# A change to a kernel

A Trainium2 kernel in raw Bass. Each change is traced through the code before it is run; then its result is given, and at the end why.

## The inputs

From the reference program:

~~~python
D_MODEL = 1024
BATCH = 1
SEQ = 512
DEPTH = 1
SSM_CH = 16
D_SSM = 512
SSM_GROUPS = D_SSM // SSM_CH
SSM_STATE = 64
N_HEADS = 8
HEAD_DIM = 64
D_ATTN = N_HEADS * HEAD_DIM
D_MIX = D_SSM + D_ATTN
IDX_HEADS = 8
IDX_DIM = 64
TOPK_MAX = 256
Q_BLOCK = 128
D_FF = 2816
CONV_W = 3
ROPE_THETA = 10000.0
EPS = 1e-6
D_IN_PROJ = D_SSM + 3 * D_ATTN + IDX_HEADS * IDX_DIM + IDX_DIM + IDX_HEADS
kernel_name = "hymba_s5_dsa_convffn_adaln"
~~~

The reference program's inputs, by name, type and shape:

~~~text
x: float32 [1, 512, 1024]
c: float32 [1, 1024]
positions: int32 [1, 512]
w_ada: float32 [1, 1024, 6144]
b_ada: float32 [1, 6144]
norm_mix: float32 [1, 1024]
w_in: float32 [1, 1024, 2632]
ssm_log_dt: float32 [1, 32]
ssm_a_re: float32 [1, 32, 64]
ssm_a_im: float32 [1, 32, 64]
ssm_b_re: float32 [1, 32, 64, 16]
ssm_b_im: float32 [1, 32, 64, 16]
ssm_c_re: float32 [1, 32, 16, 64]
ssm_c_im: float32 [1, 32, 16, 64]
ssm_d: float32 [1, 512]
ssm_w_glu: float32 [1, 512, 512]
ssm_b_glu: float32 [1, 512]
q_norm: float32 [1, 64]
k_norm: float32 [1, 64]
out_norm_ssm: float32 [1, 512]
out_norm_attn: float32 [1, 512]
w_out: float32 [1, 1024, 1024]
norm_ffn: float32 [1, 1024]
w_up: float32 [1, 1024, 5632]
conv_w: float32 [1, 3, 5632]
conv_b: float32 [1, 5632]
w_down: float32 [1, 2816, 1024]
~~~

## The kernel

This version passes the check below. Parts that the changes do not touch are left out, as marked.

~~~python
import math
from contextlib import ExitStack
import numpy as np
import concourse.bass as bass
from concourse import mybir
F32 = mybir.dt.float32
F32R = mybir.dt.float32r
I32 = mybir.dt.int32
ALU = mybir.AluOpType
ACT = mybir.ActivationFunctionType
AX = mybir.AxisListType.X
P = 128
SEQ, D_MODEL = 512, 1024
TT, KD = SEQ // P, D_MODEL // P
HEADS, HD = 8, 64
HALF = HD // 2
CH, GROUPS, STATE = 16, 32, 64
GP = GROUPS // 2
GH = GP // 2
NG = 2 * GH
CHUNK = 8
NCH = SEQ // CHUNK
TOPK = min(256, SEQ // 4)
D_FF, CONV_W = 2816, 3
FT = D_FF // P
UPS = FT // 2
EPS = 1e-6
ARENA = 26024
UNIT = 2048
TAIL = HD + HEADS
ATT_SCALE = 1.0 / math.sqrt(HD)
WI_SCALE = HEADS ** -0.5 * HD ** -0.5
MAGIC = 12582912.0
RSQRT_GUESS = 1597463007.0
TAKEN = -3.4028234663852886e38
FUTURE = -3.0e38
MASK = -1.0e30
def parts(x, bits, n):
    out = []
    for _ in range(n - 1):
        e = math.frexp(x)[1] - bits
        out.append(math.ldexp(float(round(math.ldexp(x, -e))), e))
        x -= out[-1]
    return out + [float(np.float32(x))]
TWO_PI = parts(2 * math.pi, 8, 4)
LN2 = parts(math.log(2.0), 12, 2)
U_TAIL, U_QI, U_U, U_K, U_Q, U_V, U_GLU, U_OUT = 0, 1, 3, 5, 7, 9, 11, 12
U_UP = U_OUT + 4
U_DOWN = U_UP + 2 * UPS
UNITS = U_DOWN + FT // 2
COLS = {U_U: 0, U_Q: 512, U_K: 1024, U_V: 1536, U_QI: 2048}
ATT_UNITS = TT * HEADS
# ... lines 53 to 55 left out
MIX_ORDER = (4, 5, 6, 7, 0, 1, 2, 3)
LOGITS = 3
def layer(nc, x, c, positions, w_ada, b_ada, norm_mix, w_in, ssm_log_dt, ssm_a_re, ssm_a_im, ssm_b_re,
          ssm_b_im, ssm_c_re, ssm_c_im, ssm_d, ssm_w_glu, ssm_b_glu, q_norm, k_norm, out_norm_ssm,
          out_norm_attn, w_out, norm_ffn, w_up, conv_w, conv_b, w_down, inv_freq, out):
    u_dram = nc.dram_tensor("u_dram", (SEQ, 512), F32, kind="Internal").ap()
    y_dram = nc.dram_tensor("y_dram", (SEQ, 512), F32, kind="Internal").ap()
    lag_dram = nc.dram_tensor("lag_dram", (CH, GROUPS, 2 * CHUNK - 1, CH), F32, kind="Internal").ap()
    with ExitStack() as ctx:
        def sb(name, shape, dt=F32, stack=ctx):
            return stack.enter_context(nc.sbuf_tensor(name, shape, dt))
        def sem(name):
            return ctx.enter_context(nc.semaphore(name))
        bank = [ctx.enter_context(nc.psum_tensor(f"bank{i}", [P, 512], F32)) for i in range(8)]
# ... lines 70 to 90 left out
        def cut(a, *shape):
            n = math.prod(shape)
            assert a + n <= ARENA
            v = arena[:, a:a + n]
            names = "abcd"[:len(shape)]
            if len(shape) == 1:
                return v
            return v.rearrange(f"p ({' '.join(names)}) -> p {' '.join(names)}",
                               **{k: s for k, s in zip(names, shape)})
        KEYS = [P * (t + 1) for t in range(TT)]
        KEYS_AT = [sum(KEYS[:t]) for t in range(TT)]
# ... lines 102 to 104 left out
        pre, rot = cut(12800, TT, 512), cut(14848, TT, 512)
# ... lines 106 to 125 left out
        prob, prob_t = cut(14336, 2, 512), cut(15360, 2, 512)
# ... lines 127 to 140 left out
        c_rows = xh[:, 0:2, :].rearrange("p t n -> p (t n)")[:, 0:1024].rearrange(
            "p (r a q n) -> p r a q n", r=2, a=4, q=2)
# ... lines 143 to 186 left out
        S = {n: sem(n) for n in (
# ... lines 188 to 206 left out
        def unit_view(buf, n, *shape):
            k, m = shape
            return buf[:, n % 2, 0:k * m].rearrange("p (k m) -> p k m", k=k)
        def source_of_v(E, link, half, scratch):
            gs = slice(GH * half, GH * (half + 1))
            vt, t1 = s5_vt[half], scratch.rearrange("p (g j h) -> p g j h", g=GH, j=CHUNK)
            br, bi = (s5_bb[:, i, gs].unsqueeze(2).broadcast_to([P, GH, CHUNK, CH]) for i in range(2))
            pr, pi = (power_back[:, i, :, gs].rearrange("p j g -> p g j").unsqueeze(3).broadcast_to(
                [P, GH, CHUNK, CH]) for i in range(2))
            E.tensor_tensor(vt[:, 0], br, pr, ALU.mult)
            link(E.tensor_tensor(t1, bi, pi, ALU.mult))
            link(E.tensor_tensor(vt[:, 0], vt[:, 0], t1, ALU.subtract))
            E.tensor_tensor(vt[:, 1], br, pi, ALU.mult)
            link(E.tensor_tensor(t1, bi, pr, ALU.mult))
            E.tensor_tensor(vt[:, 1], vt[:, 1], t1, ALU.add).then_inc(S["vt_ready"], 1)
        block = ctx.enter_context(nc.Block())
        @block.sync
        def _(sp):
            def load(dst, src, s):
                sp.dma_start(dst, src).then_inc(S[s], 16)
            def unit(n, dst, src):
                if n >= 2:
                    sp.wait_ge(S["lo_ready"], n - 1)
                sp.dma_start(dst, src).then_inc(S[f"raw_loaded{n % 2}"], 16)
# ... lines 231 to 263 left out
            unit(U_TAIL, unit_view(w_raw, U_TAIL, KD, TAIL), w_in_k[:, :, 2560:2560 + TAIL])
            def later_ada(first, last):
                for n in range(first, last):
                    if n < 2:
                        sp.wait_ge(S["mod_ready"], 1)
                        dst = ada_next[n]
                    elif n < 6:
                        sp.wait_ge(*((S["y_attn_ready"], TT) if n < 4 else (S["ada_used"], n - 1)))
                        dst = ada_late[n % 2]
                    else:
                        sp.wait_ge(S["ada_used"], 6)
                        sp.wait_ge(S["mix_t"], KD)
                        dst = gate2_w[n - 6]
                    a = 2048 + 512 * n
                    load(dst, wa[:, :, a:a + 512], f"ada_next_loaded{n % 2}")
            pieces = {U_QI: (0, 1), U_QI + 1: (1, 2)}
            for n0 in (U_QI, U_U, U_K, U_Q, U_V):
# ... lines 281 to 290 left out
                if n0 == U_K:
                    for t in range(TT):
                        sp.wait_ge(S["proj_read"], 4 + t + 1)
                        sp.dma_start(u_dram[t * P:(t + 1) * P, :], v_tok[:, t, :]).then_inc(S["u_stored"], 16)
            unit(U_GLU, unit_view(w_raw, U_GLU, 4, 512), ssm_w_glu[0].rearrange("(k p) n -> p k n", p=P))
            w_out_k = w_out[0].rearrange("(k p) n -> p k n", p=P)
            for n in range(2):
                unit(U_OUT + n, unit_view(w_raw, U_OUT + n, KD, 256), w_out_k[:, :, 256 * n:256 * n + 256])
            sp.wait_ge(S["c_t"], 1)
            sp.wait_ge(S["u_stored"], 16 * TT)
            load(chunk_rows, u_dram.rearrange("(c i) n -> c (i n)", i=CHUNK), "u_loaded")
# ... lines 302 to 350 left out
        def raw_count(n):
            total = 0
            for i in range(n % 2, n + 1, 2):
                total += 2 if i >= U_UP else 1
            return 16 * total
        @block.gpsimd
        def _(pool):
            G = nc.gpsimd
            chain = [0]
            def link(ins):
                chain[0] += 1
                ins.then_inc(S["pool_chain"], 1)
                pool.wait_ge(S["pool_chain"], chain[0])
            def lo(slot, width=UNIT):
                nc.gpsimd.tensor_tensor(w_lo[:, slot, 0:width], w_raw[:, slot, 0:width],
                                        w_hi[:, slot, 0:width].bitcast(F32), ALU.subtract).then_inc(S["lo_ready"], 1)
# ... lines 367 to 381 left out
            def future(t):
                pool.wait_ge(S["relu_used"], HEADS * t)
                diag = score[t][:, t * P:(t + 1) * P]
                nc.gpsimd.affine_select(out=diag, in_=diag, compare_op=ALU.is_ge, fill=FUTURE, base=0,
                                        pattern=[[-1, P]], channel_multiplier=1).then_inc(S["future_set"], 1)
# ... lines 387 to 430 left out
            def sum_squares(m):
                pool.wait_ge(S["ss_h_ready"], m + 1)
                if m == 1:
                    link(G.tensor_tensor(h_sq_sum, h_sq[:, 0], h_sq[:, 1], ALU.add))
                elif m > 1:
                    ins = G.tensor_tensor(h_sq_sum, h_sq_sum, h_sq[:, m], ALU.add)
                    if m < KD - 3:
                        link(ins)
                    else:
                        ins.then_inc(S["sq_summed"], 1)
            for n in range(U_UP + 2):
                pool.wait_ge(S["hi_ready"], n + 1)
                lo(n % 2, KD * TAIL if n == U_TAIL else UNIT)
                if U_OUT + 2 <= n < U_UP + 1:
                    sum_squares(2 * (n - U_OUT - 2))
                    sum_squares(2 * (n - U_OUT - 2) + 1)
                if n == U_K:
                    for t in range(1, TT):
                        future(t)
                if U_Q <= n <= U_V:
                    for i in (2 * (n - U_Q), 2 * (n - U_Q) + 1):
                        turn_step(2 ** i)
                if n == U_OUT:
                    pool.wait_ge(S["turned_ready"], 13)
                    for half in range(2):
                        weigh_lags(half)
                    pool.wait_ge(S["lags_stored"], 32)
                    pool.wait_ge(S["vt_ready"], 1)
                    source_of_v(G, link, 1, up32[:].rearrange("p a n -> p (a n)"))
            with pool.Fori(2, 2 * UPS + 10, 2) as j:
                for i in range(2):
                    pool.wait_ge(S["hi_ready"], j + (U_UP + i + 1))
# ... lines 463 to 466 left out
        def _(act):
            chain = [0]
            def link(ins):
                chain[0] += 1
                ins.then_inc(S["act_chain"], 1)
                act.wait_ge(S["act_chain"], chain[0])
            def hi(n, width=UNIT):
                act.wait_ge(S[f"raw_loaded{n % 2}"], raw_count(n))
                if n >= 2:
                    act.wait_ge(S["weights_used"], n - 1)
                nc.scalar.activation(w_hi[:, n % 2, 0:width], w_raw[:, n % 2, 0:width], ACT.Copy
                                     ).then_inc(S["hi_ready"], 1)
            act.wait_ge(S["c_loaded"], 16)
# ... lines 480 to 494 left out
            hi(U_QI)
            act.wait_ge(S["mod1_ready"], 1)
            for k in range(KD):
                act.wait_ge(S["x_t_ready"], k + 1)
                if k >= 2:
                    act.wait_ge(S["act_in_ready"], k - 1)
                nc.scalar.activation(up32[:, k % 2, :], bank[k % 4][:], ACT.Identity, scale=scale1[:, k:k + 1],
                                     bias=shift1[:, k:k + 1]).then_inc(S["x_t_read"], 1)
            def results(nth, n_last, dst, width=512, before=None):
                for t in range(TT):
                    if t < TT - 1:
                        act.wait_ge(S["proj_ready"], 3 * nth + t + 1)
                    else:
                        act.wait_ge(S["weights_used"], n_last + 1)
                    if before is not None:
                        before(t)
                    nc.scalar.activation(dst[:, t, 0:width], bank[t][:, 0:width], ACT.Copy).then_inc(S["proj_read"], 1)
            turned = [0]
            def turned_read(dst):
                for t in range(TT):
                    act.wait_ge(S["turned_ready"], turned[0] + 1)
                    nc.scalar.activation(dst[:, :, t * P:(t + 1) * P],
                                         bank[4 + turned[0] % 2][:].rearrange("p (g t) -> p g t", g=4), ACT.Copy
                                         ).then_inc(S["turned_read"], 1)
                    turned[0] += 1
            def squares(which):
                for t in range(TT):
                    n = 4 * which + t
                    act.wait_ge(S["proj_read"], 4 * (2 + which) + t + 1)
                    if n >= 2:
                        act.wait_ge(S["sq_used"], n - 1)
                    nc.scalar.activation(up32[:, n % 2, :], pre[:, t, :], ACT.Square).then_inc(S["ss_qk_ready"], 1)
            act.wait_ge(S["weights_used"], U_TAIL + 1)
            nc.scalar.activation(tail_t, bank[6][0:TAIL, :], ACT.Copy).then_inc(S["tail_read"], 1)
            hi(U_QI + 1)
            hi(U_U)
            act.wait_ge(S["tail_t"], 1)
            nc.scalar.activation(ki_w, bank[5][:, 0:TT * TAIL].rearrange("p (t n) -> p t n", t=TT), ACT.Copy
                                 ).then_inc(S["tail_t_read"], 1)
            act.wait_ge(S["s5_angle"], 1)
            nc.scalar.activation(s5_p[:, 8:10], s5_p[:, 6:8], ACT.Sin).then_inc(S["s5_sin"], 1)
            results(0, U_QI + 1, pre)
            hi(U_U + 1)
            hi(U_K)
            results(1, U_U + 1, v_tok)
            hi(U_K + 1)
            act.wait_ge(S["c_t"], 1)
            for r in range(2):
                for q in range(2):
                    hp = slice(64 * q, 64 * q + 64)
                    nc.scalar.activation(s5_c[hp, r],
                                         bank[5 + r][hp, :].rearrange("p (g q h) -> p g q h", g=GP, q=2)[:, :, q, :],
                                         ACT.Copy).then_inc(S["c_t_read"], 1)
            act.wait_ge(S["turned_ready"], 1)
            nc.scalar.activation(ki_hi[:], bank[4][:], ACT.Copy).then_inc(S["index_hi_ready"], 1)
            for t in range(TT):
                act.wait_ge(S["turned_ready"], t + 2)
                nc.scalar.activation(qi_hi[:, :, t * P:(t + 1) * P],
                                     bank[4 + (t + 1) % 2][:].rearrange("p (g t) -> p g t", g=4), ACT.Copy
                                     ).then_inc(S["index_hi_ready"], 1)
            turned[0] = 5
            for i in range((TT - 1) * HEADS):
                t = 1 + i // HEADS
                act.wait_ge(S["score_mm"], i + 1)
                if i >= 2:
                    act.wait_ge(S["relu_used"], i - 1)
                nc.scalar.activation(relu[:, i % 2, 0:KEYS[t]], bank[6 + i % 2][:, 0:KEYS[t]], ACT.Relu
                                     ).then_inc(S["relu_ready"], 1)
            hi(U_Q)
            results(2, U_K + 1, pre, before=lambda t: act.wait_ge(S["rot_ready"], 1 + t + 1))
            squares(0)
            hi(U_Q + 1)
            hi(U_V)
            results(3, U_Q + 1, pre, before=lambda t: act.wait_ge(S["rot_ready"], 5 + t + 1))
            squares(1)
            hi(U_V + 1)
            turned_read(k_t)
            hi(U_GLU)
            results(4, U_V + 1, v_tok, before=lambda t: act.wait_ge(S["u_stored"], 16 * TT))
            turned_read(q_t)
            hi(U_OUT)
            act.wait_ge(S["u_loaded"], 16)
            for i in range(2):
                gs = slice(NG * i, NG * (i + 1))
                nc.scalar.activation(
                    group_in[:, gs, :].rearrange("c g (i h) -> c g i h", i=CHUNK),
                    chunk_in.rearrange("c i (g h) -> c g i h", g=GROUPS)[:, gs], ACT.Copy).then_inc(S["u_grouped"], 1)
            def s5(stage, half, part):
                if stage == "x":
                    for k in (2 * half, 2 * half + 1):
                        act.wait_ge(S["x_turned"], k + 1)
                        if k == 0:
                            act.wait_ge(S["y_stored"], 16)
                        nc.scalar.activation(h_t[:, k, :], bank[6 + k % 2][:], ACT.Copy).then_inc(S["x_turned_read"], 1)
                    return
                for b in range(2):
                    i = 2 * part + b
                    src = bank[6 + b]
                    if stage == "V":
                        act.wait_ge(S["v_t"], 4 * half + i + 1)
                        if i == 0:
                            act.wait_ge(S["zeros_stored"], 32)
                            if half:
                                act.wait_ge(S["y_mm"], 2)
                        nc.scalar.activation(s5_v[half][:, 2 * i:2 * i + 2],
                                             src[:].rearrange("p (g r n) -> p g r n", g=2, r=2), ACT.Copy
                                             ).then_inc(S["v_ready"], 1)
                    elif stage == "u":
                        act.wait_ge(S["u_t"], 2 * half + i + 1)
                        nc.scalar.activation(s5_u[:, 8 * i:8 * i + 8], src[:].rearrange("p (g n) -> p g n", g=8),
                                             ACT.Copy).then_inc(S["u_t_read"], 1)
                    elif stage == "lags":
                        act.wait_ge(S["lag_mm"], 2 * half + i + 1)
                        nc.scalar.activation(lags[half][:, 4 * i:4 * i + 4],
                                             src[0:2 * CH, :].rearrange("p (g l h) -> p g l h", g=4, l=CHUNK),
                                             ACT.Copy).then_inc(S["lags_ready"], 1)
                    elif stage == "y":
                        act.wait_ge(S["y_mm"], 2 * half + i + 1)
                        g = GH * half + 4 * i
                        for q in range(2):
                            ins = nc.scalar.activation(
                                chunk_in.rearrange("c i (g q h) -> c q g i h", q=2, h=CH)[:, q, g:g + 4],
                                src[NCH * q:NCH * (q + 1), :].rearrange("c (g i h) -> c g i h", g=4, i=CHUNK), ACT.Copy)
                        ins.then_inc(S["y_read"], 1)
            for i in range(ATT_UNITS):
                t = i // HEADS
                act.wait_ge(S["logit_ready"], i + 1)
                if i >= 2:
                    act.wait_ge(S["prob_turned"], i - 1)
                nc.scalar.activation(prob[:, i % 2, 0:KEYS[t]], logit[:, i % LOGITS, 0:KEYS[t]], ACT.Exp, scale=-1.0,
                                     bias=neg_max[:, i:i + 1], accum_out=psum_p[:, i:i + 1]
                                     ).then_inc(S["prob_ready"], 1)
                if i in S5_AT:
                    s5(*S5_AT[i])
            act.wait_ge(S["y_loaded"], 16)
            for t in range(TT):
                nc.scalar.activation(y_ssm[:, t, :], y_ssm[:, t, :], ACT.Gelu_apprx_tanh).then_inc(S["gelu_ready"], 1)
            for k in range(4):
                act.wait_ge(S["g_t"], k + 1)
                if k >= 2:
                    act.wait_ge(S["glu_in"], k - 1)
                nc.scalar.activation(up32[:, k % 2, :], bank[k][:], ACT.Copy).then_inc(S["g_t_read"], 1)
            for t in range(TT):
                act.wait_ge(S["y_attn_ready"], t + 1)
                if t >= 1:
                    act.wait_ge(S["ss_y_ready"], t)
                nc.scalar.activation(square_to[t % 2], y_attn[:, t, :], ACT.Square,
                                     accum_out=ss_y[:, TT + t:TT + t + 1]).then_inc(S["ss_y_ready"], 1)
            for t in range(TT):
                if t < TT - 1:
# ... lines 645 to 651 left out
                nc.scalar.activation(up32[:, t % 2, :], bank[4 + t][:], ACT.Tanh, scale=0.5).then_inc(S["tanh_z"], 1)
            hi(U_OUT + 1)
            for t in range(TT):
                act.wait_ge(S["glu_read"], t + 1)
# ... lines 656 to 676 left out
            def hi_ahead(j, kh):
                act.wait_ge(S[f"raw_loaded{kh}"], j * 32 + (raw_count(U_UP + kh) + 32))
                act.wait_ge(S["weights_used"], j * 2 + (U_UP + kh + 1))
                nc.scalar.activation(w_hi[:, kh, :], w_raw[:, kh, :], ACT.Copy).then_inc(S["hi_ready"], 1)
            with act.Fori(0, UPS) as j:
                hi_ahead(j, 0)
# ... lines 683 to 697 left out
                for q in range(2):
                    act.wait_ge(S["ff32_ready"], j * 2 + (q + 1))
                    nc.scalar.activation(ff_hi[:, bass.ds(j * 2 + q, 1), :].rearrange("p a t -> p (a t)"),
                                         up32[:, q, :], ACT.Copy).then_inc(S["ff_hi_ready"], 1)
            for n in range(U_DOWN + 2, UNITS):
                hi(n)
            for n in range(KD):
                act.wait_ge(S["down_t"], n + 1)
                nc.scalar.activation(out_tok[:, :, n * P:(n + 1) * P], bank[n][:].rearrange("p (t d) -> p t d", t=TT),
                                     ACT.Copy).then_inc(S["sum_ready"], 1)
        @block.vector
        def _(dve):
            V = nc.vector
            count = {}
            def link(ins, s="dve_chain"):
                count[s] = count.get(s, 0) + 1
                ins.then_inc(S[s], 1)
                dve.wait_ge(S[s], count[s])
            def signal(ins, s):
                count[s] = count.get(s, 0) + 1
                ins.then_inc(S[s], 1)
            def rsqrt(y, v, t, s="dve_chain"):
                link(V.tensor_scalar(y.bitcast(I32), v.bitcast(I32), 1, None, ALU.logical_shift_right))
                link(V.tensor_scalar(y.bitcast(I32), y.bitcast(I32), -1.0, RSQRT_GUESS, ALU.mult, ALU.add))
                for n in range(3):
                    link(V.scalar_tensor_tensor(t, y, 1.0, y, ALU.mult, ALU.mult))
                    link(V.scalar_tensor_tensor(t, t, -0.5, v, ALU.mult, ALU.mult))
                    link(V.scalar_tensor_tensor(y, t, 1.5, y, ALU.add, ALU.mult), s if n == 2 else "dve_chain")
            def reduce_angle(r, k):
                link(V.tensor_scalar(k, r, 1 / (2 * math.pi), MAGIC, ALU.mult, ALU.add))
                link(V.tensor_scalar(k, k, -MAGIC, None, ALU.add))
                for part in TWO_PI:
                    link(V.scalar_tensor_tensor(r, k, -part, r, ALU.mult, ALU.add))
                pi = float(np.nextafter(np.float32(math.pi), np.float32(0)))
                link(V.tensor_scalar(r, r, pi, -pi, ALU.min, ALU.max))
            def cos_angle(out, r, s):
                link(V.scalar_tensor_tensor(out, r, -1.0, r, ALU.mult, ALU.min))
                link(V.tensor_scalar(out, out, math.pi / 2, None, ALU.add), s)
# ... lines 736 to 779 left out
            def ada(dst, src, s):
                link(V.tensor_scalar(dst, src[:, 0, :], silu_c[:, 0:1], None, ALU.mult))
                for k in range(1, KD):
                    ins = V.scalar_tensor_tensor(dst, src[:, k, :], silu_c[:, k:k + 1], dst, ALU.mult, ALU.add)
                    link(ins, s if k == KD - 1 else "dve_chain")
            def later_ada(first, last):
                for n in range(first, last):
                    dve.wait_ge(S[f"ada_next_loaded{n % 2}"], 16 * (n // 2 + 1))
                    if n < 2:
                        ada(ada_next_acc[:, n], ada_next[n], "ada_used")
                    elif n < 6:
                        ada(ada_late_acc[n - 2], ada_late[n % 2], "ada_used")
                    else:
                        ada(gate2_acc[n - 6], gate2_w[n - 6], "ada_used")
# ... lines 794 to 802 left out
            def split(k, s, ready, nth=None):
                n = k if nth is None else nth
                dve.wait_ge(S[s], n + 1)
                link(V.tensor_copy(act_hi[:, k, :], up32[:, n % 2, :]))
                signal(V.tensor_tensor(act_lo[:, k, :], up32[:, n % 2, :], act_hi[:, k, :].bitcast(F32), ALU.subtract),
                       ready)
# ... lines 809 to 840 left out
            def cmul(o_r, o_i, a_r, a_i, b_r, b_i, t1, t2, s="dve_chain"):
                V.tensor_tensor(o_r, a_r, b_r, ALU.mult)
                V.tensor_tensor(t1, a_i, b_i, ALU.mult)
                V.tensor_tensor(o_i, a_r, b_i, ALU.mult)
                link(V.tensor_tensor(t2, a_i, b_r, ALU.mult))
                V.tensor_tensor(o_r, o_r, t1, ALU.subtract)
                link(V.tensor_tensor(o_i, o_i, t2, ALU.add), s)
# ... lines 848 to 864 left out
            def rotate(src, dst, tab, t, heads, s):
# ... lines 866 to 876 left out
                link(V.tensor_tensor(dst, dst, tmp[:, 0:heads * HD], ALU.add), s)
            dve.wait_ge(S["tail_t_read"], 1)
            link(V.tensor_scalar(wi[:], ki_w[:, :, HD:TAIL], WI_SCALE, None, ALU.mult))
            for t in range(TT):
# ... lines 881 to 883 left out
            for t in range(TT):
                dve.wait_ge(S["proj_read"], t + 1)
                if t == 0:
                    dve.wait_ge(S["turned_ready"], 1)
                rotate(pre[:, t, :], rot[:, t, :], 0, t, HEADS, "rot_ready")
            dve.wait_ge(S["index_hi_ready"], 1)
            signal(V.tensor_tensor(ki_lo[:], bank[4][:], ki_hi[:].bitcast(F32), ALU.subtract), "turned_read")
# ... lines 891 to 898 left out
            def scores(t):
                for h in range(HEADS):
                    i = (t - 1) * HEADS + h
                    dve.wait_ge(S["relu_ready"], i + 1)
                    if h == 0:
                        link(V.tensor_scalar(score[t], relu[:, i % 2, 0:KEYS[t]], wi[:, t, h:h + 1], None, ALU.mult),
                             "relu_used")
                    else:
                        link(V.scalar_tensor_tensor(score[t], relu[:, i % 2, 0:KEYS[t]], wi[:, t, h:h + 1], score[t],
                                                    ALU.mult, ALU.add), "relu_used")
            def top_k(t, first=0, last=TOPK // 8):
                dve.wait_ge(S["future_set"], t)
                for _ in range(first, last):
                    link(V.max(top8, score[t]))
                    link(V.match_replace(score[t], top8, score[t], TAKEN))
                if last == TOPK // 8:
                    link(V.tensor_scalar(bias[t], score[t], TAKEN, MASK, ALU.not_equal, ALU.mult))
            def head_sums(which):
                for t in range(TT):
                    n = 4 * which + t
                    dve.wait_ge(S["ss_qk_ready"], n + 1)
                    link(V.tensor_reduce(ss_qk[:, 32 * which + 8 * t:32 * which + 8 * t + 8],
                                         up32[:, n % 2, :].rearrange("p (h d) -> p h d", h=HEADS), AX, ALU.add), "sq_used")
                w = slice(32 * which, 32 * which + 32)
                link(V.tensor_scalar(ss_qk[:, w], ss_qk[:, w], 1 / HD, EPS, ALU.mult, ALU.add))
                rsqrt(rstd_qk[:, w], ss_qk[:, w], work[:, 0:32])
            def norm_rotate(which, t):
                dve.wait_ge(S["turned_ready"], 1 + 4 + (4 if which else 0))
                rotate(pre[:, t, :], rot[:, t, :], 2 if which else 4, t, HEADS, "rot_ready" if which else "dve_chain")
                if not which:
                    rs = rstd_qk[:, 8 * t:8 * t + 8].unsqueeze(2).broadcast_to([P, HEADS, HD])
                    r3 = rot[:, t, :].rearrange("p (h d) -> p h d", h=HEADS)
                    link(V.tensor_tensor(r3, r3, rs, ALU.mult), "rot_ready")
            for t in range(1, TT):
                scores(t)
            top_k(1)
            head_sums(0)
            for t in range(TT):
                norm_rotate(0, t)
            head_sums(1)
            for t in range(TT):
                norm_rotate(1, t)
            link(V.tensor_scalar(q_scale, rstd_qk[:, 32:64], -ATT_SCALE, None, ALU.mult))
            def logits(i):
                t = i // HEADS
                dve.wait_ge(S["logit_mm"], i + 1)
                if i >= LOGITS:
                    dve.wait_ge(S["prob_ready"], i - LOGITS + 1)
                signal(V.tensor_tensor_reduce(out=logit[:, i % LOGITS, 0:KEYS[t]], in0=bank[i % 2][:, 0:KEYS[t]], in1=bias[t],
                                              scale=q_scale[:, i:i + 1], scalar=3.0e38, op0=ALU.add, op1=ALU.min,
                                              accum_out=neg_max[:, i:i + 1]), "logit_ready")
            def turned_probs(i):
                t = i // HEADS
                dve.wait_ge(S["prob_turned"], i + 1)
                if i >= 2:
                    dve.wait_ge(S["pv_done"], i - 1)
                signal(V.tensor_copy(prob_t[:, i % 2, 0:KEYS[t]], bank[2 + i % 2][:, 0:KEYS[t]]), "prob_t_ready")
            def heads_out(t):
                dve.wait_ge(S["pv_done"], HEADS * (t + 1))
                w = slice(HEADS * t, HEADS * (t + 1))
                link(V.reciprocal(rinv[:, w], psum_p[:, w]))
                signal(V.tensor_tensor(y_attn[:, t, :].rearrange("p (h d) -> p h d", h=HEADS),
                                       bank[4 + t % 2][:].rearrange("p (h d) -> p h d", h=HEADS),
                                       rinv[:, w].unsqueeze(2).broadcast_to([P, HEADS, HD]), ALU.mult), "y_attn_ready")
            def by_channel(v, n=GP):
                return v.unsqueeze(2).broadcast_to([P, n, CH])
            dve.wait_ge(S["s5_loaded"], 32)
            t1, t2 = (cut(a, GP, CH) for a in (22952, 23208))
            cmul(s5_bb[:, 0], s5_bb[:, 1], s5_b[:, 0], s5_b[:, 1], by_channel(cf_r), by_channel(cf_i), t1, t2)
            dve.wait_ge(S["d_loaded"], 32)
            dve.wait_ge(S["ident_ready"], 1)
            mask = work[0:2 * CH, 0:CH]
# ... lines 971 to 973 left out
            for q in range(2):
                hp = slice(64 * q, 64 * q + 64)
                ins = V.tensor_copy(bb_diag[hp, :, :, CH * q:CH * q + CH], s5_bb[hp])
            signal(ins, "bb_ready")
            def add_d(half):
                for i in range(2):
                    dve.wait_ge(S["lags_ready"], 2 * half + i + 1)
                    g = 4 * i
                    signal(V.tensor_tensor(lags[half][:, g:g + 4, 0, :], lags[half][:, g:g + 4, 0, :],
                                           d_eye[:, GH * half + g:GH * half + g + 4, :], ALU.add), "lag_d_added")
            def scan(half, part):
                gs = slice(GH * half, GH * (half + 1))
                flat = lambda v: v.rearrange("p g c -> p (g c)")
                er, ei = flat(turn[:, 0, gs]), flat(turn[:, 1, gs])
                zr, zi = s5_z
# ... lines 989 to 1011 left out
                link(V.tensor_tensor(b, a, e2, ALU.mult))
                link(V.tensor_tensor(a, a, e1, ALU.mult))
                for q in range(2):
                    hp = slice(64 * q, 64 * q + 64)
                    V.tensor_tensor(s5_x[hp, 0, :, q, 1:NCH], a[hp], z1[hp], ALU.subtract)
                    ins = V.tensor_tensor(s5_x[hp, 1, :, q, 1:NCH], b[hp], z2[hp], ALU.add)
                link(ins, "s5_state")
            dve.wait_ge(S["weights_used"], U_V + 2)
            source_of_v(V, link, 0, s5_mem[:, 7168:8192])
            link(V.memset(s5_mem[:, 5120:7168], 0.0))
            dve.wait_ge(S["turn_ready"], 1)
            for i in range(ATT_UNITS + 1):
                if i < ATT_UNITS:
                    logits(i)
                if i >= 1:
                    turned_probs(i - 1)
                    if i % HEADS == 0 and i // HEADS >= 2:
                        heads_out(i // HEADS - 2)
                if i < 8:
                    top_k(2, 2 * i, 2 * i + 2)
                elif i < 24:
                    top_k(3, i - 8, i - 7)
                for back in (1, 2, 3):
                    stage, half, part = S5_AT.get(i - back, ("none", 0, 0))
                    if stage == "lags" and back == 1:
                        add_d(half)
                    elif stage == "states":
                        scan(half, back - 1)
            heads_out(TT - 1)
            for k in range(4):
                dve.wait_ge(S["g_t_read"], k + 1)
                link(V.tensor_copy(act_hi[:, k, :], up32[:, k % 2, :]))
                signal(V.tensor_tensor(act_lo[:, k, :], up32[:, k % 2, :], act_hi[:, k, :].bitcast(F32), ALU.subtract),
                       "glu_in")
            def norm_y(w, y, scale):
                ws = slice(4 * w, 4 * w + 4)
                link(V.tensor_scalar(ss_y[:, ws], ss_y[:, ws], scale * scale / 512, EPS, ALU.mult, ALU.add))
                rsqrt(rstd_y[:, ws], ss_y[:, ws], work[:, 0:4])
                if scale != 1:
                    link(V.tensor_scalar(rstd_y[:, ws], rstd_y[:, ws], scale, None, ALU.mult))
                for t in range(TT):
                    signal(V.tensor_scalar(y[:, t, :], y[:, t, :], rstd_y[:, 4 * w + t:4 * w + t + 1], None, ALU.mult),
                           "yn_ready")
            dve.wait_ge(S["ss_y_ready"], TT)
            norm_y(1, y_attn, 1)
            later_ada(2, 3)
            for t in range(TT):
                dve.wait_ge(S["tanh_z"], t + 1)
                signal(V.scalar_tensor_tensor(y_ssm[:, t, :], up32[:, t % 2, :], 1.0, y_ssm[:, t, :], ALU.add, ALU.mult),
                       "glu_read")
            dve.wait_ge(S["ss_y_ready"], 2 * TT)
            norm_y(0, y_ssm, 0.5)
            dve.wait_ge(S["weights_used"], U_GLU + 1)
            for n, k in enumerate(MIX_ORDER):
                split(k, "mix_t_read", "mix_in", n)
            later_ada(3, 6)
            for m in range(KD):
                if m % 2 == 0:
                    dve.wait_ge(S["out_mm"], m // 2 + 1)
                else:
                    dve.wait_ge(S["weights_used"], U_OUT + m // 2 + 1)
                signal(V.scalar_tensor_tensor(h_t[:, m], bank[(m + 4) % 8][:], gate1[:, m:m + 1], h_t[:, m],
                                              ALU.mult, ALU.add), "h_ready")
                if m == 5:
                    dve.wait_ge(S["ada_sum_ready"], 3)
                    sums = bank[5][:, 0:2 * KD].rearrange("p (v k) -> p v k", v=2)
                    b = vec_cols[:, C_BADA + 3 * KD:C_BADA + 5 * KD].rearrange("p (v k) -> p v k", v=2)
                    link(V.tensor_tensor(mod_cols[:, 3:5, :], sums, b, ALU.add))
                    link(V.scalar_tensor_tensor(scale2, scale2, 1.0, vec_cols[:, C_NFFN:C_NFFN + KD], ALU.add, ALU.mult))
            dve.wait_ge(S["ss_h_mm"], 1)
            link(V.tensor_scalar(ss_h, bank[4][:, 0:TT], 1 / D_MODEL, EPS, ALU.mult, ALU.add))
            rsqrt(rstd_h, ss_h, work[:, 64:68])
            for t in range(TT):
                ins = V.tensor_scalar(rstd_diag[:, t], ident[:], rstd_h[:, t:t + 1], None, ALU.mult)
            signal(ins, "rstd_diag_ready")
            dve.wait_ge(S["rstd_spread"], 1)
            for k in range(KD):
                if k == 0:
                    signal(V.scalar_tensor_tensor(up32[:, 0], h_t[:, 0], scale2[:, 0:1], bank[6][:], ALU.mult, ALU.mult),
                           "hn_ready")
                if k + 1 < KD:
                    if k >= 1:
                        dve.wait_ge(S["mlp_in"], k)
                    signal(V.scalar_tensor_tensor(up32[:, (k + 1) % 2], h_t[:, k + 1], scale2[:, k + 1:k + 2], bank[6][:],
                                                  ALU.mult, ALU.mult), "hn_ready")
                dve.wait_ge(S["hn_hi_ready"], k + 1)
                signal(V.scalar_tensor_tensor(act_lo[:, k, :], up32[:, k % 2], shift2[:, k:k + 1],
                                              act_hi[:, k, :].bitcast(F32), ALU.add, ALU.subtract), "mlp_in")
            later_ada(6, 8)
# ... lines 1101 to 1129 left out
        def _(pe):
            T = nc.tensor
            def mm3(dst, lhs_hi, lhs_lo, rhs_hi, rhs_lo, start, stop):
                T.matmul(dst, lhs_hi, rhs_hi, start=start, stop=False)
                T.matmul(dst, lhs_hi, rhs_lo, start=False, stop=False)
                return T.matmul(dst, lhs_lo, rhs_hi, start=False, stop=stop)
            def flip(dst, src, n=P, at=0):
                return T.matmul(dst, src, ident[at:at + n, at:at + n], is_transpose=True, start=True, stop=True)
            def over_partitions(dst, acc):
                for i in range(4):
                    ins = T.matmul(dst[:, i:i + 1], acc[:, i * P:(i + 1) * P], ones[:, 0:1], start=True, stop=True)
                return ins
# ... lines 1142 to 1150 left out
            for k in range(KD):
# ... lines 1152 to 1156 left out
                if k == 3:
                    pe.wait_ge(S["ones_ready"], 1)
                    for i in range(4):
                        if i == 1:
                            pe.wait_ge(S["ada_acc_pool"], 1)
                        else:
                            pe.wait_ge(S["ada_acc_ready"], max(i, 1))
                        ins = over_partitions(bank[5][:, 4 * i:4 * i + 4], ada_first_acc[:, i])
                    ins.then_inc(S["mod_ready"], 1)
            def tail():
                n = U_TAIL
                pe.wait_ge(S["lo_ready"], n + 1)
                pe.wait_ge(S["x_t_read"], KD)
                wh, wl = unit_view(w_hi, n, KD, TAIL), unit_view(w_lo, n, KD, TAIL)
                for k in range(KD):
                    pe.wait_ge(S["act_in_ready"], k + 1)
                    ins = mm3(bank[6][0:TAIL, :], wh[:, k, :], wl[:, k, :], act_hi[:, k, :], act_lo[:, k, :],
                              k == 0, k == KD - 1)
                ins.then_inc(S["weights_used"], 1)
            def turn_tail():
                pe.wait_ge(S["tail_read"], 1)
                pe.wait_ge(S["mod1_ready"], 1)
                for t in range(TT):
                    ins = flip(bank[5][:, t * TAIL:(t + 1) * TAIL], tail_t[:, t * P:(t + 1) * P], TAIL)
                ins.then_inc(S["tail_t"], 1)
            def later_ada(n):
                pe.wait_ge(S["ada_used"], n + 1)
                over_partitions(bank[7][:, 4 * n:4 * n + 4], ada_next_acc[:, n]).then_inc(S["ada_sum_ready"], 1)
            def project(n0, nth, banks=0, out_sem="proj_ready", free=None, between={}):
                for kh in range(2):
                    n = n0 + kh
                    pe.wait_ge(S["lo_ready"], n + 1)
                    wh, wl = unit_view(w_hi, n, 4, 512), unit_view(w_lo, n, 4, 512)
                    for t in range(TT):
                        ts = slice(t * P, (t + 1) * P)
                        if kh == 0 and free is not None:
                            pe.wait_ge(S[free], 4 * (nth - 1) + t + 1)
                        for i in range(4):
                            k = 4 * kh + i
                            ins = mm3(bank[banks + t][:], act_hi[:, k, ts], act_lo[:, k, ts], wh[:, i, :], wl[:, i, :],
                                      k == 0, k == KD - 1)
                        if t == TT - 1:
                            ins.then_inc(S["weights_used"], 1)
                        elif kh == 1:
                            ins.then_inc(S[out_sem], 1)
                        if (kh, t) in between:
                            between[kh, t]()
            turned = [0]
            def turn_heads(rot_before):
                for t in range(TT):
                    pe.wait_ge(S["rot_ready"], rot_before + t + 1)
                    pe.wait_ge(S["turned_read"], max(turned[0] - 1, 1))
                    for g in range(4):
                        ins = flip(bank[4 + turned[0] % 2][:, g * P:(g + 1) * P], rot[:, t, g * P:(g + 1) * P])
                    ins.then_inc(S["turned_ready"], 1)
                    turned[0] += 1
            tail()
            project(U_QI, 0, between={(0, 0): turn_tail, (0, 3): lambda: later_ada(0), (1, 3): lambda: later_ada(1)})
            project(U_U, 1, free="proj_read")
            pe.wait_ge(S["rot_ready"], 1)
            pe.wait_ge(S["mod1_ready"], 1)
            for t in range(TT):
                ins = flip(bank[4][:, t * P:(t + 1) * P], rot[:, 0, t * P:(t + 1) * P])
            ins.then_inc(S["turned_ready"], 1)
            turned[0] = 1
            pe.wait_ge(S["c_rows_loaded"], 64)
            pe.wait_ge(S["tail_t_read"], 1)
            for r in range(2):
                for a in range(4):
                    ins = flip(bank[5 + r][:, P * a:P * (a + 1)], c_rows[:, r, a].rearrange("p q n -> p (q n)"))
            ins.then_inc(S["c_t"], 1)
            pe.wait_ge(S["c_t_read"], 4)
            turn_heads(1)
            pe.wait_ge(S["turned_read"], 5)
            pe.wait_ge(S["ada_sums_read"], 1)
            for i in range((TT - 1) * HEADS):
                t, h = 1 + i // HEADS, i % HEADS
                if i >= 2:
                    pe.wait_ge(S["relu_ready"], i - 1)
                hp = slice(64 * (h % 2), 64 * (h % 2) + 64)
                ts, ks = slice(t * P, (t + 1) * P), slice(0, KEYS[t])
                mm3(bank[6 + i % 2][:, ks], qi_hi[hp, h // 2, ts], qi_lo[hp, h // 2, ts], ki_hi[hp, ks], ki_lo[hp, ks],
                    True, True).then_inc(S["score_mm"], 1)
            project(U_K, 2, free="proj_read")
            project(U_Q, 3, free="proj_read")
            project(U_V, 4, free="proj_read", between={(0, 3): lambda: turn_heads(5)})
            turn_heads(9)
            pe.wait_ge(S["proj_read"], 20)
            pe.wait_ge(S["turned_read"], 13)
            def logits(i):
                t, h = i // HEADS, i % HEADS
                hp = slice(64 * (h % 2), 64 * (h % 2) + 64)
                if i >= 2:
                    pe.wait_ge(S["logit_ready"], i - 1)
                T.matmul(bank[i % 2][:, 0:KEYS[t]], q_t[hp, h // 2, t * P:(t + 1) * P], k_t[hp, h // 2, 0:KEYS[t]],
                         start=True, stop=True).then_inc(S["logit_mm"], 1)
            def turn_probs(i):
                t = i // HEADS
                pe.wait_ge(S["prob_ready"], i + 1)
                if i >= 2:
                    pe.wait_ge(S["prob_t_ready"], i - 1)
                for s in range(t + 1):
                    ins = flip(bank[2 + i % 2][:, s * P:(s + 1) * P], prob[:, i % 2, s * P:(s + 1) * P])
                ins.then_inc(S["prob_turned"], 1)
            def values(i):
                t, h = i // HEADS, i % HEADS
                pe.wait_ge(S["prob_t_ready"], i + 1)
                if h == 0 and t >= 2:
                    pe.wait_ge(S["y_attn_ready"], t - 1)
                for s in range(t + 1):
                    ins = T.matmul(bank[4 + t % 2][:, h * HD:(h + 1) * HD], prob_t[:, i % 2, s * P:(s + 1) * P],
                                   v_tok[:, s, h * HD:(h + 1) * HD], start=(s == 0), stop=(s == t))
                ins.then_inc(S["pv_done"], 1)
            def s5(stage, half, part):
                b0 = 4 * half
# ... lines 1272 to 1338 left out
            for i in range(ATT_UNITS + 2):
# ... lines 1340 to 1345 left out
                if i in S5_AT:
                    s5(*S5_AT[i])
            pe.wait_ge(S["prob_t_ready"], ATT_UNITS)
            pe.wait_ge(S["y_attn_ready"], TT)
            pe.wait_ge(S["gelu_ready"], TT)
# ... lines 1351 to 1409 left out
                    def product(q, i):
                        k = 4 * kh + i
                        qs = slice(q * P, (q + 1) * P)
                        return mm3(bank[q][:], wh[:, i, qs], wl[:, i, qs], act_hi[:, k, :], act_lo[:, k, :],
                                   k == 0, k == KD - 1)
# ... lines 1415 to 1476 left out
INPUTS = ["x", "c", "positions", "w_ada", "b_ada", "norm_mix", "w_in", "ssm_log_dt", "ssm_a_re", "ssm_a_im",
          "ssm_b_re", "ssm_b_im", "ssm_c_re", "ssm_c_im", "ssm_d", "ssm_w_glu", "ssm_b_glu", "q_norm", "k_norm",
          "out_norm_ssm", "out_norm_attn", "w_out", "norm_ffn", "w_up", "conv_w", "conv_b", "w_down"]
def kernel(**inputs):
# ... lines 1481 to 1486 left out
    for name, a in given:
        a = np.ascontiguousarray(a)
        arrays[f"in_{name}"] = a
        args.append(nc.dram_tensor(f"in_{name}", a.shape, mybir.dt.from_np(a.dtype), kind="ExternalInput").ap())
    out = nc.dram_tensor("out", (1, SEQ, D_MODEL), F32, kind="ExternalOutput").ap()
# ... lines 1492 to 1495 left out
~~~

## The check

Each version is built for the chip and then run in the instruction-level simulator with its race detector on. The run must end, and the outputs must be finite and agree with the reference within bounds. A version can fail by a data race, a semaphore race, a deadlock, NaN or inf, wrong values, a read of memory that it has not written, or a refusal by the build. The simulator fills memory that was never written with NaN and refuses most reads of bytes that still belong to an earlier tile.

## Change 1, to the kernel above

~~~diff
--- before.py
+++ after.py
@@ -444,7 +444,7 @@
                 if U_OUT + 2 <= n < U_UP + 1:
                     sum_squares(2 * (n - U_OUT - 2))
                     sum_squares(2 * (n - U_OUT - 2) + 1)
-                if n == U_K:
+                if n == U_Q:
                     for t in range(1, TT):
                         future(t)
                 if U_Q <= n <= U_V:
@@ -553,6 +553,8 @@
                                      bank[4 + (t + 1) % 2][:].rearrange("p (g t) -> p g t", g=4), ACT.Copy
                                      ).then_inc(S["index_hi_ready"], 1)
             turned[0] = 5
+            hi(U_Q)
+            results(2, U_K + 1, pre, before=lambda t: act.wait_ge(S["rot_ready"], 1 + t + 1))
             for i in range((TT - 1) * HEADS):
                 t = 1 + i // HEADS
                 act.wait_ge(S["score_mm"], i + 1)
@@ -560,8 +562,6 @@
                     act.wait_ge(S["relu_used"], i - 1)
                 nc.scalar.activation(relu[:, i % 2, 0:KEYS[t]], bank[6 + i % 2][:, 0:KEYS[t]], ACT.Relu
                                      ).then_inc(S["relu_ready"], 1)
-            hi(U_Q)
-            results(2, U_K + 1, pre, before=lambda t: act.wait_ge(S["rot_ready"], 1 + t + 1))
             squares(0)
             hi(U_Q + 1)
             hi(U_V)
@@ -616,6 +616,13 @@
                                 chunk_in.rearrange("c i (g q h) -> c q g i h", q=2, h=CH)[:, q, g:g + 4],
                                 src[NCH * q:NCH * (q + 1), :].rearrange("c (g i h) -> c g i h", g=4, i=CHUNK), ACT.Copy)
                         ins.then_inc(S["y_read"], 1)
+            def turned_probs(i):
+                t = i // HEADS
+                act.wait_ge(S["prob_turned"], i + 1)
+                if i >= 2:
+                    act.wait_ge(S["pv_done"], i - 1)
+                nc.scalar.activation(prob_t[:, i % 2, 0:KEYS[t]], bank[2 + i % 2][:, 0:KEYS[t]], ACT.Copy
+                                     ).then_inc(S["prob_t_ready"], 1)
             for i in range(ATT_UNITS):
                 t = i // HEADS
                 act.wait_ge(S["logit_ready"], i + 1)
@@ -624,8 +631,11 @@
                 nc.scalar.activation(prob[:, i % 2, 0:KEYS[t]], logit[:, i % LOGITS, 0:KEYS[t]], ACT.Exp, scale=-1.0,
                                      bias=neg_max[:, i:i + 1], accum_out=psum_p[:, i:i + 1]
                                      ).then_inc(S["prob_ready"], 1)
+                if i >= 1:
+                    turned_probs(i - 1)
                 if i in S5_AT:
                     s5(*S5_AT[i])
+            turned_probs(ATT_UNITS - 1)
             act.wait_ge(S["y_loaded"], 16)
             for t in range(TT):
                 nc.scalar.activation(y_ssm[:, t, :], y_ssm[:, t, :], ACT.Gelu_apprx_tanh).then_inc(S["gelu_ready"], 1)
@@ -932,9 +942,11 @@
             for t in range(1, TT):
                 scores(t)
             top_k(1)
+            top_k(2, 0, 4)
             head_sums(0)
             for t in range(TT):
                 norm_rotate(0, t)
+            top_k(2, 4, 8)
             head_sums(1)
             for t in range(TT):
                 norm_rotate(1, t)
@@ -947,12 +959,6 @@
                 signal(V.tensor_tensor_reduce(out=logit[:, i % LOGITS, 0:KEYS[t]], in0=bank[i % 2][:, 0:KEYS[t]], in1=bias[t],
                                               scale=q_scale[:, i:i + 1], scalar=3.0e38, op0=ALU.add, op1=ALU.min,
                                               accum_out=neg_max[:, i:i + 1]), "logit_ready")
-            def turned_probs(i):
-                t = i // HEADS
-                dve.wait_ge(S["prob_turned"], i + 1)
-                if i >= 2:
-                    dve.wait_ge(S["pv_done"], i - 1)
-                signal(V.tensor_copy(prob_t[:, i % 2, 0:KEYS[t]], bank[2 + i % 2][:, 0:KEYS[t]]), "prob_t_ready")
             def heads_out(t):
                 dve.wait_ge(S["pv_done"], HEADS * (t + 1))
                 w = slice(HEADS * t, HEADS * (t + 1))
@@ -1024,11 +1030,10 @@
                 if i < ATT_UNITS:
                     logits(i)
                 if i >= 1:
-                    turned_probs(i - 1)
                     if i % HEADS == 0 and i // HEADS >= 2:
                         heads_out(i // HEADS - 2)
                 if i < 8:
-                    top_k(2, 2 * i, 2 * i + 2)
+                    top_k(2, 8 + i, 9 + i)
                 elif i < 24:
                     top_k(3, i - 8, i - 7)
                 for back in (1, 2, 3):
@@ -1056,6 +1061,8 @@
             norm_y(1, y_attn, 1)
             later_ada(2, 3)
             for t in range(TT):
+                if t == 2:
+                    later_ada(3, 4)
                 dve.wait_ge(S["tanh_z"], t + 1)
                 signal(V.scalar_tensor_tensor(y_ssm[:, t, :], up32[:, t % 2, :], 1.0, y_ssm[:, t, :], ALU.add, ALU.mult),
                        "glu_read")
@@ -1064,7 +1071,7 @@
             dve.wait_ge(S["weights_used"], U_GLU + 1)
             for n, k in enumerate(MIX_ORDER):
                 split(k, "mix_t_read", "mix_in", n)
-            later_ada(3, 6)
+            later_ada(4, 6)
             for m in range(KD):
                 if m % 2 == 0:
                     dve.wait_ge(S["out_mm"], m // 2 + 1)
@@ -1202,31 +1209,39 @@
                         if (kh, t) in between:
                             between[kh, t]()
             turned = [0]
+            def turn_head(t, rot_before):
+                pe.wait_ge(S["rot_ready"], rot_before + t + 1)
+                pe.wait_ge(S["turned_read"], max(turned[0] - 1, 1))
+                for g in range(4):
+                    ins = flip(bank[4 + turned[0] % 2][:, g * P:(g + 1) * P], rot[:, t, g * P:(g + 1) * P])
+                ins.then_inc(S["turned_ready"], 1)
+                turned[0] += 1
             def turn_heads(rot_before):
                 for t in range(TT):
-                    pe.wait_ge(S["rot_ready"], rot_before + t + 1)
-                    pe.wait_ge(S["turned_read"], max(turned[0] - 1, 1))
-                    for g in range(4):
-                        ins = flip(bank[4 + turned[0] % 2][:, g * P:(g + 1) * P], rot[:, t, g * P:(g + 1) * P])
-                    ins.then_inc(S["turned_ready"], 1)
-                    turned[0] += 1
+                    turn_head(t, rot_before)
             tail()
             project(U_QI, 0, between={(0, 0): turn_tail, (0, 3): lambda: later_ada(0), (1, 3): lambda: later_ada(1)})
             project(U_U, 1, free="proj_read")
-            pe.wait_ge(S["rot_ready"], 1)
-            pe.wait_ge(S["mod1_ready"], 1)
-            for t in range(TT):
-                ins = flip(bank[4][:, t * P:(t + 1) * P], rot[:, 0, t * P:(t + 1) * P])
-            ins.then_inc(S["turned_ready"], 1)
-            turned[0] = 1
-            pe.wait_ge(S["c_rows_loaded"], 64)
-            pe.wait_ge(S["tail_t_read"], 1)
-            for r in range(2):
-                for a in range(4):
-                    ins = flip(bank[5 + r][:, P * a:P * (a + 1)], c_rows[:, r, a].rearrange("p q n -> p (q n)"))
-            ins.then_inc(S["c_t"], 1)
-            pe.wait_ge(S["c_t_read"], 4)
-            turn_heads(1)
+            def turn_keys():
+                pe.wait_ge(S["rot_ready"], 1)
+                pe.wait_ge(S["mod1_ready"], 1)
+                for t in range(TT):
+                    ins = flip(bank[4][:, t * P:(t + 1) * P], rot[:, 0, t * P:(t + 1) * P])
+                ins.then_inc(S["turned_ready"], 1)
+                turned[0] = 1
+            def turn_c():
+                pe.wait_ge(S["c_rows_loaded"], 64)
+                pe.wait_ge(S["tail_t_read"], 1)
+                for r in range(2):
+                    for a in range(4):
+                        ins = flip(bank[5 + r][:, P * a:P * (a + 1)], c_rows[:, r, a].rearrange("p q n -> p (q n)"))
+                ins.then_inc(S["c_t"], 1)
+            def turn_first_queries():
+                pe.wait_ge(S["c_t_read"], 4)
+                turn_head(0, 1)
+            project(U_K, 2, free="proj_read", between={
+                (0, 0): turn_keys, (0, 1): turn_c, (0, 3): turn_first_queries, (1, 0): lambda: turn_head(1, 1),
+                (1, 1): lambda: turn_head(2, 1), (1, 2): lambda: turn_head(3, 1)})
             pe.wait_ge(S["turned_read"], 5)
             pe.wait_ge(S["ada_sums_read"], 1)
             for i in range((TT - 1) * HEADS):
@@ -1237,7 +1252,6 @@
                 ts, ks = slice(t * P, (t + 1) * P), slice(0, KEYS[t])
                 mm3(bank[6 + i % 2][:, ks], qi_hi[hp, h // 2, ts], qi_lo[hp, h // 2, ts], ki_hi[hp, ks], ki_lo[hp, ks],
                     True, True).then_inc(S["score_mm"], 1)
-            project(U_K, 2, free="proj_read")
             project(U_Q, 3, free="proj_read")
             project(U_V, 4, free="proj_read", between={(0, 3): lambda: turn_heads(5)})
             turn_heads(9)
~~~

### Trace

1. The diff, in order.
- Pool: the `future(t)` loop moves from `n == U_K` (5) to `n == U_Q` (7); touches `score`, `relu_used`, `future_set`.
- ACT: `hi(U_Q)` and `results(2, ...)` move before the 24 Relu trips; touches `w_hi` slot 1, `pre`, banks 0-3, `proj_read`.
- ACT gains `turned_probs`, taken from DVE; banks 2-3, `prob_t`, `prob_t_ready`.
- DVE: `top_k(2)` is divided into rounds 0-3, 4-7, then one per trip.
- DVE: its `turned_probs` and waits on `prob_turned` and `pv_done` go.
- DVE: `later_ada(3, 4)` enters the tanh loop at `t == 2`; the later call becomes `(4, 6)`.
- PE: key, C and index-query transposes go between parts of `project(U_K)`, which moves before the scores; banks 0-6.

2. Pool. Can the later `future` starve a wait? `lo(5)` and `lo(6)` now run straight through, giving `lo_ready` 6 and 7 for both halves of `project(U_K)`. At n=7 Pool needs `hi_ready` 8. ACT issues `hi(7)` before the Relu loop, waiting `weights_used` >= 6, which PE gives at (0,3) of `project(U_K)`. After `lo(7)`, `future(1..3)` waits for `relu_used` 8, 16, 24. Neither `relu_ready` nor `score_mm` needs `lo(8)`. DVE finishes `scores(1..3)` before it waits for `future_set`. No cycle arises here.

3. PE inside `project(U_K)`. At (0,0), `free` asks `proj_read` >= 5, from `results(1)` trip 0. `turn_keys` then wants `rot_ready` 1 and writes bank 4; project uses banks 0-3. DVE reaches its query rotations after `turned_ready` 1 and needs only `proj_read` 1..4. At (0,1) `turn_c` writes banks 5 and 6 after `tail_t_read`, which is after the tail result was read from bank 6. ACT waits for `c_t` only after `results(1)` and `hi(6)`; `hi(6)` needs `weights_used` 5, already given by U_U+1. So ACT does reach the C copies, and `project` (0,2), (0,3) find `proj_read` 7, 8.

4. Query heads. At (0,3), `c_t_read` >= 4 frees bank 5; the head has `turned[0]` = 1, bank 5, and waits `rot_ready` 2, `turned_read` 1. That read is `ki_lo`, preceded by `ki_hi` on ACT, which waits `turned_ready` 1. Head 1 uses bank 4, with the same `turned_read` 1 proving both reads of bank 4. Head 2 uses bank 5 and waits 2; head 3 uses bank 4 and waits 3. The low-part lines are left out, but ACT's `turned_ready` t+2 for t=0..3 is 2..5 as before, and the counts they rely on keep their order. The second half's `lo_ready` 7 does not depend on these reads. Scores on banks 6-7 follow `c_t_read` 4, `turned_read` 5 and `ada_sums_read` 1.
The open sums are in banks 0-3 and the transposes clear bits only in their own banks 4-6, by the Trainium skill's PSUM page, so no partial sum is lost.

5. ACT `results(2)`. Trip 0 waits `proj_ready` 7 and `rot_ready` 2; trip 3 waits `weights_used` 7 and `rot_ready` 5. Each `rot_ready` follows the rotation reading `pre[t]`, so overwriting the index queries is ordered. DVE's next `rot` writes wait `turned_ready` 5. Afterwards `project(U_Q)` asks `proj_read` 9..12, present.
Does `relu` share bytes with `pre` (12800..14847)? Formerly Pool's `future` stood before `lo(6)`, so `results(2)` was ordered after `relu_used` 24; that order is gone. The cut that places `relu` is among lines left out, so this remains open. `score` cannot overlap `pre`: `top_k(2)` and `top_k(3)` read it after the K and Q results have passed through `pre`.

6. The squares and later weights. `squares(0)` n=2 waits `sq_used` 1, from `head_sums(0)`, behind `top_k(1)` and `top_k(2, 0, 4)`. These need `future_set` 2, reached by Pool at n=7 without `hi(8)`. `hi(8)` comes after, then `lo(8)`, then PE's second half of U_Q. No wait points back.

7. Rounds of `top_k(2)`: 0-3, 4-7, then i=0 gives (8,9), i=7 gives (15,16). `TOPK // 8` is 16, so `bias[2]` is written at i=7; first needed by `logits(16)`. `top_k(3)` is unchanged: its last is (15,16) at i=23, before `logits(24)`. No round is lost or repeated.

8. ACT `turned_probs`. Source is fp32 PSUM, destination fp32 SBUF; both legal for ScalarE. Trip i=0: Exp 0 only. Trip 1: Exp 1, then copy 0 waits `prob_turned` 1. Trip 10: copy 9 waits `prob_turned` 10 and `pv_done` 8, so values(7), last reader of slot 1, is complete. The last copy, 31, runs after the loop with `pv_done` 30.
PE `turn_probs(i)` waits `prob_t_ready` i-1, so bank 2+i%2 has been read by copy i-2. `values(i)` waits i+1. After the loop PE waits `prob_t_ready` 32 before banks 2-3 are reused.
First write of `prob_t` (15360..16383) overlaps `rot`: `turned_read(q_t)` made ACT wait for `turned_ready` 13, after every PE read of `rot`.

9. Deadlock in attention? PE's trip lines are left out; the loop of 34 trips matches logits i, turn i-1, values i-2. In that order values(i-2) needs copy i-2, issued in ACT trip i-1 ahead of that trip's `s5`, and needing only turn i-2 and values i-4. That closes. At DVE i=16, `heads_out(0)` waits `pv_done` 8, long past; values(16) waits `y_attn_ready` 1 from that trip.

10. Orders DVE lost with the two waits. `heads_out` waits `pv_done` itself, and this chain covers ACT's `psum_p`. For `scan`, DVE still waits `logit_mm` i+1, and PE logits(i) follows PE's earlier `s5` matmuls; matmuls complete in program order by the Trainium skill's TensorE page. `add_d` has its own `lags_ready` waits. The ordering of DVE behind ACT's most recent `s5` work is thinner by about a trip; part of `scan` is left out, so that cannot be fully closed.

11. `later_ada(3, 4)`. It waits `ada_next_loaded1` 32; SP's n=3 load shares the `y_attn_ready` TT condition with n=2, though its call site is hidden. Could ACT be stuck meanwhile? At `t == 2`, `glu_read` is already 2. The gates in the tanh lines are left out; two `up32` slots need at most `glu_read` 2 for t=3, so ACT can finish tanh and `hi(U_OUT + 1)`. The sum raises `ada_used` to 4; SP's n=4 waits 3 and n=5 waits 4, in order, so each reused `ada_late` slot is free. Whether `ada_late_acc[1]` shares bytes with something live is not shown.

12. Weighing. Every printed wait closes. The riskiest new access is ACT's `prob_t` write, closed by `act.wait_ge(S["pv_done"], i - 1)` and PE's `prob_t_ready` waits. Left over are hidden placements, `relu` against `pre` above all, and the scan's unseen orders; either would show as a data race. The forecast is a pass.

Verdict before the run: it passes the check (chance of passing: 77 in 100).

### Result

The version passed the check.

## Why change 1 passed

A near version deadlocked:

~~~text
DeadlockException: Deadlock detected!
simulate(): machine quiescent with 36 timeline(s) still parked — deadlock:
  core 0 I-116: parked on SemWait { wait: SyncWait { sync_type: semaphore, id: 130, ant_name: Some("lo_ready"), wait_mode: sem_ge_imm, wait_value: Some(7), wait_reg: None }, receive_overhead_ns: 0 }
  core 0 I-1811: parked on SemWait { wait: SyncWait { sync_type: semaphore, id: 170, ant_name: Some("index_hi_ready"), wait_mode: sem_ge_imm, wait_value: Some(3), wait_reg: None }, receive_overhead_ns: 7 }
[cut]
~~~

From that version to this one:

~~~diff
--- before.py
+++ after.py
@@ -445,5 +445,5 @@
                     sum_squares(2 * (n - U_OUT - 2))
                     sum_squares(2 * (n - U_OUT - 2) + 1)
-                if n == U_K:
+                if n == U_Q:
                     for t in range(1, TT):
                         future(t)
~~~

The tightest place is `project(U_K)`, which now stands before the score matmuls. Its second half waits for `lo_ready` 7, the increment of Pool's `lo` for n = 6. The Relu loop, and so `relu_used`, depends on scores that PE issues only after that projection. The line that keeps this sound is `if n == U_Q:`. Pool runs `lo` for 5, 6 and 7 first, and only then does `future(1)` wait for `relu_used` 8. `hi(U_Q)` stands ahead of the Relu loop on ACT, so Pool's `hi_ready` 8 does not wait for scores either.

With `if n == U_K:` Pool enters `future(1)` after `lo` of n = 5. `relu_used` 8 needs Relus, which need `score_mm`, which needs PE past the second half of `project(U_K)`, which needs `lo_ready` 7. That cycle follows from the code.

The message fits. One instruction is parked on `lo_ready` 7; it does not name the engine, and both PE's wait and SP's load of unit 8 (`n - 1`) ask for 7. Another is parked on `index_hi_ready` 3, the count after query head 1. That head is turned only after part (1, 0) of the same projection. The waiter is likely DVE, in lines left out.

On a chip. No chip run of this version is shown, and a pass in the simulator leaves that open.

The trace in hindsight. The forecast was right. Step 2 decided it, with step 3: Pool passes `lo` for 6 and 7 before it waits for `relu_used`. Step 12 calls the `prob_t` write the riskiest access, but the near version's run points to the order that step 2 closes.

Step 9 is false in "needing only turn i-2 and values i-4". On ACT, copy i-2 also stands behind Exp i-1, which waits for `logit_ready` i. PE issues logits i-1 a trip earlier by that step's own order, so it still closes.

Step 5's reason for `score` covers only t = 2 and 3, not `score[1]`.

The pass settles, in the simulator, the doubts over `relu` against `pre`, the scan's order in step 10 and `ada_late_acc` in step 11. Steps 4, 9, 10 and 11 rested partly on left-out lines.

To carry over. When a projection is moved ahead of work that another engine's loop waits for, check that this loop still produces every weight unit the projection needs before it reaches that wait.
